# A change to a kernel

A Trainium2 kernel in raw Bass. Each change is traced through the code before it is run; then its result is given, and at the end why.

## The inputs

From the reference program:

~~~python
D_MODEL = 1024
BATCH = 1
SEQ = 256
DEPTH = 2
CTX_LEN = 256
GRID_W = 64
EPS = 1e-6
MLSTM_HEADS = 4
MLSTM_HEAD_DIM = D_MODEL // 8
MLSTM_WIDTH = MLSTM_HEADS * MLSTM_HEAD_DIM
MLSTM_CHUNK = 128
FORGET_BIAS = 4.0
SGU_GROUPS = 4
SGU_WIDTH = D_MODEL // 4
SGU_CHUNK = 128
CONV_WIDTH = D_MODEL // 4
CONV_K = 31
MIX_WIDTH = MLSTM_WIDTH + SGU_WIDTH + CONV_WIDTH
FFN_HIDDEN = int(math.ceil(8 * D_MODEL / 3 / 256)) * 256
Q_OFF = 0
K_OFF = MLSTM_WIDTH
V_OFF = 2 * MLSTM_WIDTH
O_OFF = 3 * MLSTM_WIDTH
GATE_OFF = 4 * MLSTM_WIDTH
SGU_OFF = GATE_OFF + 4 * MLSTM_HEADS
CONV_OFF = SGU_OFF + 2 * SGU_WIDTH
IN_COLS = CONV_OFF + 2 * CONV_WIDTH
HEAD_DIM = 64
N_HEADS = D_MODEL // HEAD_DIM
HEADS_A = N_HEADS // 2
HEADS_B = N_HEADS - HEADS_A
GQA_GROUP = 4
KV_A = HEADS_A // GQA_GROUP
KV_B = HEADS_B // GQA_GROUP
WINDOW = 128
Q_BLOCK = 128
HEADS_C = D_MODEL // (2 * HEAD_DIM)
FFN_HIDDEN_2 = ((8 * D_MODEL // 3 + 255) // 256) * 256
ROPE_THETA = 10000.0
NEG_INF = -1e30
def setup_inputs(seed=0):
    out = dict(first_inputs(seed))
    for name, value in second_inputs(seed + 1).items():
        if name != "x":
            out[name + "_2"] = value
    return out
def setup_inputs(seed=0):
    import zlib
    import numpy as np
    out = dict(_drawn_inputs(seed))
    spreads = {}
    factors = {'norm1_g': 5.265,
     'mlstm_g': 8.0,
     'sgu_ln_g': 8.0,
     'sgu_ln_b': 8.0,
     'sgu_b': 8.0,
     'conv_b': 8.0,
     'conv_ln_g': 8.0,
     'conv_ln_b': 8.0,
     'norm2_g': 6.511,
     'final_g': 2.76,
     'norm_mix_w_2': 8.0,
     'norm_ffn_w_2': 6.717,
     'ev_qn_a_2': 8.0,
     'ev_kn_a_2': 8.0,
     'ev_qn_b_2': 8.0,
     'ev_kn_b_2': 8.0,
     'ev_sink_a_2': 8.0,
     'od_qn_2': 8.0,
     'od_kn_2': 8.0,
     'od_lq1_2': 64.0,
     'od_lk1_2': 64.0,
     'od_lq2_2': 4.819,
     'od_lk2_2': 53.261,
     'od_subln_2': 64.0}
    for name, (base, spread) in spreads.items():
        noise = np.random.default_rng([zlib.crc32(name.encode()), seed]).standard_normal(out[name].shape)
        drawn = base * np.exp(spread * noise) if base else spread * noise
        out[name] = __import__('jax').numpy.asarray(drawn.astype(out[name].dtype))
    for name, factor in factors.items():
        out[name] = (out[name] * factor).astype(out[name].dtype)
    return out
~~~

## The kernel

This version passes the check below. Parts that the changes do not touch are left out, as marked.

~~~python
import math
import numpy as np
import concourse.bass as bass
from concourse import mybir
from concourse.alu_op_type import AluOpType as ALU
F32 = mybir.dt.float32
F32R = mybir.dt.float32r
ACT = mybir.ActivationFunctionType
AX = mybir.AxisListType
P = 128
D = 1024
KD = D // P
SEQ = 256
TOK = 2 * SEQ
TC = TOK // P
X, C = slice(0, SEQ), slice(SEQ, TOK)
EPS = 1e-6
GRID_W = 64
HEADS, HD = 4, 128
# ... lines 20 to 22 left out
SGU_COL = 4 * 512 + 16
HEAD_DIM = 64
SCALE = HEAD_DIM ** -0.5
NEG = -1e30
LAM_INIT = 0.8 - 0.6 * math.exp(-0.3)
SLOT = KD * 256
SLOTS = 4
# ... lines 30 to 41 stand in the diff
SIDES = 2
class Signal:
    def __init__(self, nc, name, parts):
        self.sem, self.begin, n = nc.alloc_semaphore(name), {}, 0
# ... lines 46 to 48 left out
    def at(self, part, i):
        return self.sem, self.begin[part] + i + 1
    def end(self, part):
        return self.sem, self.begin[part, "end"]
# ... lines 53 to 56 left out
class Plan:
# ... lines 58 to 63 left out
    def items(self):
        A = self.A
        self.item, self.proj, self.outp, self.gu, self.down = [], {}, {}, {}, {}
        def add(*a):
            self.item.append(Item(*a))
            return len(self.item) - 1
        for L in range(4):
            if L < 2:
                w = A["w_in"][L]
                columns = [SGU_COL + 256 * j for j in range(4)] + [256 * j for j in range(8)]
# ... lines 74 to 80 stand in the diff
            self.outp[L] = [add(w_out, 0, KD, 256 * j, 256) for j in range(4)]
            for part, pairs, row0, nk in ((0, range(6), 0, 12), (1, range(6, 11), 12, 10)):
# ... lines 83 to 90 left out
    def schedule(self):
        self.mod_steps, self.mod_turn, self.mod_end = {}, {}, {}
        self.load_before = {}
        places = [(("start", k), -1) for k in range(KD)]
        places += [(("proj", 0, e), self.proj[0][e // 2]) for e in range(24) if e % 3 < 2]
# ... lines 96 to 103 stand in the diff
            places += [(("down", L, 1, f), self.down[L, 1][f]) for f in down1]
        assert len(places) == 4 * 3 * KD
        for s, (place, g) in enumerate(places):
            self.mod_steps.setdefault(place, []).append(s)
            if s + SIDES < len(places) and s + SIDES >= KD:
                before = g + 6 if g >= 0 else SLOTS
                self.load_before.setdefault(before, []).append(s + SIDES)
# ... lines 111 to 117 stand in the diff
        nc = self.nc
        def sb(name, *shape):
            return nc.alloc_sbuf_tensor(name, list(shape), F32)
        self.ident, self.mean_d, self.mean_c = sb("ident", P, P), sb("mean_over_d", P, P), sb("mean_over_256", P, P)
        self.halves, self.swap = sb("mean_over_head_halves", P, P), sb("rope_swap", P, P)
        self.cos, self.sin = sb("cos", P, SEQ), sb("sin", P, SEQ)
        self.blocked, self.window = sb("blocked", P, 2, P), sb("window", P, 2, P)
        self.eps = sb("eps", P, 1)
# ... lines 126 to 138 left out
        self.sinks, self.nsinks = sb("sinks", P, 8), sb("minus_sinks", P, 8)
# ... lines 140 to 144 left out
        region = nc.sbuf_base + (-nc.sbuf_base) % 64
# ... lines 146 to 149 left out
        at = nc.alloc_sbuf_tensor_at
        self.yT = at("yT", [P, KD, TOK], F32, offset=y_at)
        self.gate_high = at("gate_weights_high", [P, KD, P], F32R, offset=y_at)
        self.gate_low = at("gate_weights_low", [P, KD, P], F32R, offset=y_at + KD * P * 4)
        self.big = at("big", [P, 24, TOK], F32, offset=region)
# ... lines 155 to 157 left out
        self.h_high = at("input_high", [P, KD, TOK], F32R, offset=scr_at + 2048 * 4)
        self.h_low = at("input_low", [P, KD, TOK], F32R, offset=scr_at + (2048 + KD * TOK) * 4)
        self.bank = [nc.alloc_psum_tensor(f"bank{b}", [P, 512], F32) for b in range(8)]
# ... lines 161 to 165 left out
        yT, big = self.yT, self.big
# ... lines 167 to 171 left out
        self.H, self.v_x, self.ks, self.Cst, self.hx, self.den, self.hb = self.cut(
            2048, (TC, HEADS * HD), (TC, HEADS, W1), (2, 3, HD), (2, 3, W1), (2, TC, W1), (2, TC), (TC, HD))
        spare = big[:, U_T:24, :]
# ... lines 175 to 186 stand in the diff
        for dims in shapes:
            n = int(np.prod(dims))
            assert at + n <= self.SCR, (at, n)
            a = self.scr[:, at:at + n]
            if len(dims) > 1:
                names = "abcd"[:len(dims)]
                a = a.rearrange(f"p ({' '.join(names)}) -> p {' '.join(names)}", **{x: d for x, d in zip(names, dims)})
            out.append(a)
            at += n
# ... lines 196 to 201 stand in the diff
        return self.scr[:, 0:TOK] if third == 0 else self.rs[:, :]
    def parts(self, g):
        it = self.item[g]
        return [w[:, g % 2, 0:it.k * it.c].rearrange("p (k c) -> p k c", k=it.k) for w in (self.w_high, self.w_low)]
    def signals(self):
        nc = self.nc
        def S(name, *parts):
            return Signal(nc, name, parts)
# ... lines 210 to 218 left out
        self.params_v, self.lam_exp = S("parameters_derived", (0, 9)), S("lambda_exponents", (0, 2))
# ... lines 220 to 235 left out
        self.norm_t, self.norm_high, self.norm_low = S("inputs_scaled", *normed), S("inputs_high", *normed), S("inputs_low", *normed)
        self.final_scaled = S("final_norm_applied", (0, 8))
        self.projected = S("projection_tiles_out", *((L, N_TILES[L]) for L in layers))
        self.y_high, self.y_low = S("mixed_high", *((L, 8) for L in layers)), S("mixed_low", *((L, 8) for L in layers))
# ... lines 240 to 243 left out
        two = range(2)
# ... lines 245 to 265 left out
        self.post_turned, self.y_made = S("mlstm_heads_turned", *((L, 4) for L in two)), S("mlstm_heads_out", *((L, 4) for L in two))
        att, tiles, units = (2, 3), {2: 10, 3: 16}, {2: 64, 3: 16}
        self.v_turned, self.v_tokens = S("values_turned", (2, 2), (3, 8)), S("values_out", (2, 2), (3, 8))
# ... lines 269 to 284 stand in the diff
        w = (m.A["w_mod"], m.A["mod_w_2"])[third // 6][third // 3 % 2]
        if s >= SIDES:
            sp.wait_ge(*m.stepped.at(0, s - SIDES))
        at = THIRD * (third % 3)
# ... lines 289 to 305 left out
    for L in range(2):
# ... lines 307 to 309 left out
def tensor_program(m, pe):
    bank, ident, xT, yT, big = m.bank, m.ident, m.xT, m.yT, m.big
    h_high, h_low = m.h_high, m.h_low
    def mm(o, w, r, start, stop, shared=False):
        return pe.matmul(o, w, r, start=start, stop=stop, skip_group_check=shared)
    def mm3(o, w, x, start, stop):
        mm(o, w[0], x[0], start, False)
        mm(o, w[0], x[1], False, False)
        return mm(o, w[1], x[0], False, stop)
    def turn(o, a):
        return pe.transpose(o, a, ident[0:a.shape[0], 0:a.shape[0]])
# ... lines 321 to 332 left out
    def mod_turn(third):
        picked = ident[:, :].rearrange("p (j r) -> p j r", j=4)[:, :, 0:2]
        rows = m.mod_rows(third)
# ... lines 336 to 339 left out
    def modulate(*place):
        if place in m.mod_turn:
            mod_turn(m.mod_turn[place])
        for s in m.mod_steps.get(place, ()):
            mod_step(s)
    def add_square(place, k, t, b=7):
        if place == "first":
            pe.wait_ge(*m.first_squared.at(0, k))
        else:
# ... lines 349 to 366 stand in the diff
        n = N_OUT[L]
        for e in range(8):
            projected_tile(L, e, n, lambda k: m.norm_low.at(("mix", L), 2 * k + 1))
# ... lines 370 to 455 left out
        units = [(h, d) for h in range(HEADS) for d in range(2)]
# ... lines 457 to 504 left out
    def mixer_out(L):
        n = N_OUT[L]
        per = n // SEQ
        for e in range(KD):
            g, t = m.outp[L][e // 2], e % 2
            hi, lo = m.parts(g)
            c = slice(t * P, (t + 1) * P)
            if e >= 4:
                pe.wait_ge(*m.added.at(("out", L), per * (e - 3) - 1))
            for k in range(KD):
# ... lines 515 to 521 stand in the diff
                add_square(("out", L), e - 1, slice(0, n))
            modulate("out", L, e)
        add_square(("out", L), KD - 1, slice(0, n))
    def hidden(L, pairs):
        n = N_OUT[L]
        per = n // SEQ
        for p in pairs:
            gate, up = m.gu[L, p]
            for t in range(2):
                f, c = 2 * p + t, slice(t * P, (t + 1) * P)
                for side, g in enumerate((gate, up)):
                    hi, lo = m.parts(g)
# ... lines 534 to 546 left out
    def down(L, part, place):
# ... lines 548 to 574 left out
    def to_tokens(L, i_, tile, b):
        for c in range(TC):
            i = turn(bank[b][:, c * P:(c + 1) * P], big[:, tile, c * P:(c + 1) * P])
        i.then_inc(m.v_turned.sem, 1)
    def norm_rope(L, tiles, sq):
        def summed(e):
            tile, n_ = tiles[e]
            pe.wait_ge(*m.head_sq.at(L, e))
            if e >= 2:
                pe.wait_ge(*m.head_root.at(L, 2 * (e - 2) + 1))
            mm(bank[e % 2][:, 0:n_], m.halves[:, :], sq[:, e % 2, 0:n_], True, True).then_inc(m.head_sum.sem, 1)
        def rotated(e):
            pe.wait_ge(*m.head_scaled.at(L, e))
            if e >= 2:
                pe.wait_ge(*m.rotated.at(L, 3 * (e - 2)))
            mm(bank[2 + e % 2][:, X], m.swap[:, :], big[:, tiles[e][0], X], True, True).then_inc(m.swapped.sem, 1)
        for e in range(len(tiles) + 2):
            if e < len(tiles):
                summed(e)
            if 2 <= e:
                rotated(e - 2)
            modulate("rope", L, e)
    def attend(L, units, Pb, PT, width):
        s_banks, t_banks, o_banks = (0, 1, 2, 7), (3, 4), (5, 6)
        maps = len(units[0]["maps"])
# ... lines 600 to 641 left out
    def from_tokens(L, o_tm, chunks):
        for k in range(KD):
            b = bank[4 + k % 4]
            if k >= 4:
                pe.wait_ge(*m.y_low.at(L, k - 4))
# ... lines 647 to 665 stand in the diff
        pe.wait_ge(*m.projected.end(L))
        norm_rope(L, odd_tiles(m), m.od_sq)
        pe.wait_ge(*m.rotated.end(L))
        for h in range(8):
            if h >= 4:
                pe.wait_ge(*m.v_tokens.at(L, h - 4))
            to_tokens(L, h, 16 + h, h % 4)
        pe.wait_ge(*m.v_tokens.end(L))
# ... lines 674 to 685 left out
    for L in range(2):
# ... lines 687 to 697 left out
    mixer_out(2)
    feed_forward(2)
# ... lines 700 to 722 stand in the diff
        key0=0, mask=None, sink=None, v=lambda c, h=h: m.od_v[:, h, c, :], out=m.od_o[:, tb, h * P:(h + 1) * P])
        for h in range(8) for tb in range(2)]
def vector_program(m, dve):
    bank, xT, yT, big, cols, rs = m.bank, m.xT, m.yT, m.big, m.cols, m.rs
    tt, ts, stt, column = dve.tensor_tensor, dve.tensor_scalar, dve.scalar_tensor_tensor, m.column
    def muladd(o, a, s, b, op0=ALU.mult, op1=ALU.add):
        return stt(out=o, in0=a, scalar=s, in1=b, op0=op0, op1=op1)
# ... lines 730 to 736 left out
    def next_weights(g):
        if g + 1 < len(m.item):
            low_weights(g + 1)
    def bias(third):
        l4, at = third // 3, 16 * (third % 3)
# ... lines 742 to 745 left out
    def modulate(*place):
        if place in m.mod_turn:
            bias(m.mod_turn[place])
    def gains(l4, which):
        at, s = ((N1, 8), (N2, 32))[which]
# ... lines 751 to 754 left out
    def normed(which, L, n, place, also=None):
# ... lines 756 to 766 left out
        for i in range(KD * per):
            k, v = i // per, i % per
            t = slice(v * SEQ, (v + 1) * SEQ)
            if k >= 2:
                dve.wait_ge(*m.norm_low.at(part, i - 2 * per))
            muladd(m.t_[:, k % 2, t], xT[:, k, t], m.coef[:, which, v, k:k + 1], rs[:, t], ALU.mult, ALU.mult).then_inc(m.norm_t.sem, 1)
# ... lines 773 to 776 left out
    def rest_of_parameters():
        dve.wait_ge(*m.tables_in.end(0))
        dve.wait_ge(*m.columns_in.end(0))
# ... lines 780 to 786 stand in the diff
            tt(m.lamv[:, 4, :], m.lamv[:, 2 * n, :], m.lamv[:, 2 * n + 1, :], ALU.mult).then_inc(m.params_v.sem, 1)
            dve.wait_ge(*m.params_v.at(0, 3 + 2 * n))
            dve.tensor_reduce(m.lams[:, n:n + 1], m.lamv[:, 4, :], AX.X, ALU.add).then_inc(m.params_v.sem, 1)
        dve.wait_ge(*m.lam_exp.end(0))
        tt(m.lams[:, 4:5], m.lams[:, 3:4], m.lams[:, 2:3], ALU.subtract).then_inc(m.params_v.sem, 1)
        dve.wait_ge(*m.params_v.at(0, 7))
        ts(m.lams[:, 5:6], m.lams[:, 4:5], LAM_INIT, None, ALU.subtract).then_inc(m.params_v.sem, 1)
# ... lines 794 to 815 left out
    def maxima(L, steps):
# ... lines 817 to 843 left out
        gain = column(L_TAB[L], (SL_G, CL_G)[which], 2)
# ... lines 845 to 854 left out
        y_, ps = yT[:, 4 + j, 0:n], bank[7][:, 0:n]
# ... lines 856 to 864 left out
        rows = SEQ // GRID_W
# ... lines 866 to 874 left out
        out, n, before = [], 2, [1] * len(chains_)
# ... lines 876 to 891 left out
        for o, i_, t, before, at in taps:
# ... lines 893 to 995 left out
        units = [(h, d) for h in range(HEADS) for d in range(2)]
# ... lines 997 to 1069 left out
    def to_tokens(L, i, o, b):
        dve.wait_ge(*m.v_turned.at(L, i))
        dve.tensor_copy(o, bank[b][:, :].rearrange("p (c q) -> p c q", c=TC)).then_inc(m.v_tokens.sem, 1)
    def norm_rope(L, tiles, gain_of, r_, t1):
        def scaled(e):
            tile, n_ = tiles[e]
            x = big[:, tile, 0:n_]
            dve.wait_ge(*m.head_root.at(L, 2 * e + 1))
            muladd(x, x, gain_of(tile), r_[:, e % 3, 0:n_], ALU.mult, ALU.mult).then_inc(m.head_scaled.sem, 1)
        def rotated(e):
            xx = big[:, tiles[e][0], X]
            dve.wait_ge(*m.swapped.at(L, e))
            tt(t1[:, e % 2, :], bank[2 + e % 2][:, X], m.sin[:, :], ALU.mult).then_inc(m.rotated.sem, 1)
            tt(xx, xx, m.cos[:, :], ALU.mult).then_inc(m.rotated.sem, 1)
            dve.wait_ge(*m.rotated.at(L, 3 * e + 1))
            tt(xx, xx, t1[:, e % 2, :], ALU.add).then_inc(m.rotated.sem, 1)
        for e in range(len(tiles) + 2):
            if 1 <= e <= len(tiles):
                scaled(e - 1)
            if 2 <= e:
                rotated(e - 2)
            modulate("rope", L, e)
    def attend(L, units, Pb, PT, st, width):
        maps = len(units[0]["maps"])
# ... lines 1094 to 1137 left out
        def product(e):
            u, b = units[e], bank[o_banks[e % 2]]
            dve.wait_ge(*m.att_prod.at(L, e))
            if maps == 1:
                dve.wait_ge(*m.att_norm.at(L, 2 * e + 1 if e < 32 else 64 + e - 32))
# ... lines 1143 to 1145 left out
            i.then_inc(m.att_out.sem, 1)
        for e in range(len(units) + 3):
            if e < len(units):
                scores(e)
            if 2 <= e < len(units) + 2:
# ... lines 1151 to 1168 stand in the diff
        dve.wait_ge(*m.att_out.end(L))
        ts(sq, ov, 2.0 ** -40, 2.0 ** 60, ALU.mult, ALU.min).then_inc(m.sub_v.sem, 1)
        dve.wait_ge(*m.sub_v.at(L, 0))
        ts(sq, sq, -2.0 ** 60, None, ALU.max).then_inc(m.sub_v.sem, 1)
        dve.wait_ge(*m.sub_v.at(L, 1))
        tt(sq, sq, sq, ALU.mult).then_inc(m.sub_v.sem, 1)
        dve.wait_ge(*m.sub_v.at(L, 2))
        dve.tensor_reduce(ms, sq, AX.X, ALU.add).then_inc(m.sub_v.sem, 1)
        dve.wait_ge(*m.sub_v.at(L, 3))
        ts(ok, ms, 3.4028235e38 * 2.0 ** -80, 2.0 ** -40, ALU.is_le, ALU.mult).then_inc(m.sub_v.sem, 1)
# ... lines 1179 to 1218 left out
    for L in range(2):
# ... lines 1220 to 1233 left out
def scalar_program(m, act):
    bank, xT, yT, big, cols, rs = m.bank, m.xT, m.yT, m.big, m.cols, m.rs
    F, column = act.activation, m.column
    def ln_exp_tables():
        act.preload_act_table_set("natural_log_exp_and_others")
# ... lines 1239 to 1247 left out
    def next_weights(g):
        if g + 1 < len(m.item):
            high_weights(g + 1)
# ... lines 1251 to 1253 left out
    def modulate(*place):
        if place not in m.mod_end:
            return
        third = m.mod_end[place]
        act.wait_ge(*m.stepped.at(0, KD * third + KD - 1))
        F(m.mod_rows(third), m.mod_bank(third)[:, :], ACT.Copy).then_inc(m.mod_out.sem, 1)
        if third == 5:
            condition(1)
# ... lines 1262 to 1282 left out
        g_, a, bias = m.r1[0:64, :], m.r2[0:64, :], column(L_TAB[L], B_GATE)
# ... lines 1284 to 1289 left out
        F(a, a, ACT.Exp, scale=-1.0).then_inc(m.gate_act.sem, 1)
        act.wait_ge(*m.gate_act.at(L, 3))
        F(a, a, ACT.Ln, bias=m.orow[:, 0:1]).then_inc(m.gate_act.sem, 1)
# ... lines 1293 to 1306 left out
    def layer_norm(L, which, part, n):
# ... lines 1308 to 1314 left out
        elif part == 1:
# ... lines 1316 to 1319 left out
            F(m.ln_r[:, 0:n], m.ln_r[:, 0:n], ACT.Exp, scale=-0.5).then_inc(m.ln_s.sem, 1)
        else:
            bias = column(L_TAB[L], (SL_B, CL_B)[which], 2)
            for j in range(2):
                act.wait_ge(*m.ln_v.at(L, 4 * which + 2 + j))
                o = yT[:, 6 + j, 0:n] if which else x[:, j, 0:n]
                F(o, x[:, j, 0:n], ACT.Silu if which else ACT.Identity, bias=bias[:, j:j + 1]).then_inc(m.ln_s.sem, 1)
    def sgu_tokens(L, j, n):
# ... lines 1328 to 1336 stand in the diff
        if L == 1:
            act.wait_ge(*m.norm_low.end(("mix", 1)))
            act.dma_start(xT[:, :, C], m.A["p_ctx_2"]).then_inc(m.context_in.sem, 16)
# ... lines 1340 to 1395 left out
        F(ms, ms, ACT.Ln, bias=m.eps[:, :], scale=1.0 / HD).then_inc(m.post_s.sem, 1)
        act.wait_ge(*m.post_s.at(L, 4))
        F(ms, ms, ACT.Exp, scale=-0.5).then_inc(m.post_s.sem, 1)
# ... lines 1399 to 1429 left out
    def down(L, part, after=None):
# ... lines 1431 to 1449 left out
    def norm_rope(L, tiles, sq, r_, finished=None):
        ln_exp_tables()
        def squares(e):
            tile, n_ = tiles[e]
            if e >= 2:
                act.wait_ge(*m.head_sum.at(L, e - 2))
            act.wait_ge(*m.projected.at(L, tile))
            F(sq[:, e % 2, 0:n_], big[:, tile, 0:n_], ACT.Square).then_inc(m.head_sq.sem, 1)
        def root(e):
            n_ = tiles[e][1]
            act.wait_ge(*m.head_sum.at(L, e))
            if e >= 3:
                act.wait_ge(*m.head_scaled.at(L, e - 3))
            F(r_[:, e % 3, 0:n_], bank[e % 2][:, 0:n_], ACT.Ln, bias=m.eps[:, :]).then_inc(m.head_root.sem, 1)
            act.wait_ge(*m.head_root.at(L, 2 * e))
            F(r_[:, e % 3, 0:n_], r_[:, e % 3, 0:n_], ACT.Exp, scale=-0.5).then_inc(m.head_root.sem, 1)
        for e in range(len(tiles) + 2):
            if e < len(tiles):
                squares(e)
            if 1 <= e <= len(tiles):
                root(e - 1)
            if 2 <= e and finished:
                finished(e - 2, tiles[e - 2][0])
            modulate("rope", L, e)
    def attend(L, units, Pb, PT, st):
        maps = len(units[0]["maps"])
# ... lines 1476 to 1488 left out
                    F(t[:, 3:4], m.sinks[:, u["sink"]:u["sink"] + 1], ACT.Exp, bias=t[:, 1:2]).then_inc(m.att_sink.sem, 1)
        def turned(e):
            nk = TOK - units[e]["key0"]
            if e % 2:
                act.wait_ge(*m.att_turned.at(L, e))
                if e >= 3:
                    act.wait_ge(*m.att_prod.at(L, e - 3))
                F(PT[:, e % 3, 0:nk], bank[4][:, 0:nk], ACT.Copy).then_inc(m.att_pt_s.sem, 1)
        for e in range(len(units) + 2):
            if e < len(units):
# ... lines 1499 to 1523 stand in the diff
            if e % 2 == 0:
                next_weights(m.proj[L][e // 2])
# ... lines 1526 to 1549 left out
    for L in range(2):
# ... lines 1551 to 1582 left out
    swap = np.zeros((P, P), f)
# ... lines 1584 to 1602 left out
def packed(inputs):
    i = inputs
    f = np.float32
    rows = np.zeros((6, P, P), f)
# ... lines 1607 to 1609 left out
    for at, a in ((0, i["c"]), (8, i["c_ctx"]), (16, i["c_2"]), (24, i["c_ctx_2"]), (FINAL_G, i["final_g"])):
# ... lines 1611 to 1614 left out
        for at, a in ((B_MOD, i["b_mod"]), (N1, i["norm1_g"]), (N2, i["norm2_g"]), (M_G, i["mlstm_g"]), (SL_G, i["sgu_ln_g"]),
                      (SL_B, i["sgu_ln_b"]), (C_B, i["conv_b"]), (CL_G, i["conv_ln_g"]), (CL_B, i["conv_ln_b"])):
# ... lines 1617 to 1619 left out
        for kind, to in enumerate((0, 64, 32, 96)):
            rows[t, B_GATE, to:to + 4] = b_in[2048 + 4 * kind:2052 + 4 * kind]
        t = 4 + l
        for at, a in ((B_MOD, i["mod_b_2"]), (N1, i["norm_mix_w_2"]), (N2, i["norm_ffn_w_2"])):
            put(t, at, a[l])
    for t, at, a in ((4, QN_A, "ev_qn_a_2"), (4, KN_A, "ev_kn_a_2"), (4, QN_B, "ev_qn_b_2"), (4, KN_B, "ev_kn_b_2"),
# ... lines 1626 to 1631 stand in the diff
        "p_columns": np.ascontiguousarray(rows.transpose(2, 0, 1)),
        "p_sgu_wT": np.ascontiguousarray(i["sgu_w"].transpose(3, 0, 1, 2)),
# ... lines 1634 to 1654 left out
~~~

## The check

Each version is built for the chip and then run in the instruction-level simulator with its race detector on. The run must end, and the outputs must be finite and agree with the reference within bounds. A version can fail by a data race, a semaphore race, a deadlock, NaN or inf, wrong values, a read of memory that it has not written, or a refusal by the build. The simulator fills memory that was never written with NaN and refuses most reads of bytes that still belong to an earlier tile.

## Change 1, to the kernel above

~~~diff
--- before.py
+++ after.py
@@ -30,12 +30,15 @@
 HUGE = 3.0e38
 B_MOD, N1, N2 = 0, 48, 56
 B_QKVO, B_SC, M_G, SL_G, SL_B, C_B, CL_G, CL_B, B_GATE = 64, 80, 88, 92, 94, 96, 98, 100, 102
-QN_A, KN_A, QN_B, KN_B, SUB = 64, 65, 66, 67, 68
+QN_A, KN_A, QN_B, KN_B, SUB, SINK = 64, 65, 66, 67, 68, 69
 FINAL_G = 32
 G_TAB, CW_TAB, L_TAB = 0, 1, (2, 3, 4, 5)
 Q_T, K_T, V_T, O_T, U_T, SV_T, CA_T, CG_T = 0, 4, 8, 12, 16, 18, 20, 22
 N_OUT = (TOK, SEQ, TOK, SEQ)
 N_TILES = (24, 24, 12, 24)
+EVEN_TILES = (4, 5, 10, 11, 0, 1, 2, 3, 6, 7, 8, 9)
+EVEN_NORMED = (0, 2, 4, 5, 6, 7, 8, 9, 10, 11)
+GROUPS, PAIRS, LINKS = 4, 6, 6
 STEPS = ((2, 3, 0, 1), (3, 2, 1, 0))
 G_, W_, E_, KW_ = (0, 0), (0, 64), (1, 0), (1, 64)
 THIRD = 2048
@@ -74,7 +77,7 @@
                 w_out, w_gu, w_down = A["w_out"][L], A["w_gu"][L], A["w_down"][L]
             else:
                 w = A[("ev_w_in_2", "od_w_in_2")[L - 2]][0]
-                columns = [256 * j for j in range(N_TILES[L] // 2)]
+                columns = [256 * j for j in ((2, 5, 0, 1, 3, 4) if L == 2 else range(N_TILES[L] // 2))]
                 w_out = A[("ev_w_out_2", "od_w_out_2")[L - 2]][0]
                 w_gu, w_down = A["ffn_w_in_2"][L - 2], A["ffn_w_out_2"][L - 2]
             self.proj[L] = [add(w, 0, KD, c, 256) for c in columns]
@@ -96,8 +99,7 @@
         for L, down0, down1 in ((0, range(0, 8, 2), range(6)), (2, (0, 4), ())):
             if L == 2:
                 places += [(("mlstm", 1, e), self.proj[1][-1]) for e in range(1, 9)]
-                places += [(("proj", 2, e), self.proj[2][e // 2]) for e in range(1, 12, 2)]
-                places += [(("rope", 2, e), self.proj[2][-1]) for e in (0, 4)]
+                places += [(("proj", 2, e), self.proj[2][e // 2]) for e in range(8)]
             places += [(("hidden", L, f), self.gu[L, f // 2][1]) for f in range(12)]
             places += [(("down", L, 0, f), self.down[L, 0][f]) for f in down0]
             places += [(("hidden", L, f), self.gu[L, f // 2][1]) for f in range(12, 22)]
@@ -111,7 +113,7 @@
             if s % KD == KD - 1:
                 self.mod_end[place] = s // KD
         turns = [("proj", 0, 11), ("proj", 0, 23), ("hidden", 0, 8), ("down", 0, 0, 7), ("hidden", 0, 20), ("down", 0, 1, 6),
-                 ("mlstm", 1, 9), ("rope", 2, 8), ("hidden", 2, 8), ("hidden", 2, 14), ("down", 2, 1, 0)]
+                 ("mlstm", 1, 9), ("proj", 2, 9), ("hidden", 2, 8), ("hidden", 2, 14), ("down", 2, 1, 0)]
         for third, place in enumerate(turns):
             self.mod_turn[place] = third + 1
     def memory(self):
@@ -175,12 +177,21 @@
         self.k_tm = spare[:, 0:4, :].rearrange("p c (h q) -> p c h q", h=HEADS)
         self.E, self.sT = spare[:, 4:6, :], spare[:, 6:8, :]
         self.post_sq, self.post_ms = self.cut(2048 + TC * HEADS * HD, (TC * HEADS, HD), (TC * HEADS,))
-        self.kd, self.ev_v, self.ev_sq, self.ev_r, self.ev_t1, self.ev_P, self.ev_PT, self.ev_st = self.cut(
-            0, (2, 2, TOK), (2, TC, P), (2, TOK), (3, TOK), (2, SEQ), (4, 1, TOK), (3, TOK), (8, 1, 6))
+        self.kd, self.ev_v = self.cut(0, (2, TOK), (2, TC, P))
+        self.ev_sq, self.ev_r, self.ev_t1 = yT[:, 2:4, :], yT[:, 4:7, :], yT[:, 7, :].rearrange("p (b n) -> p b n", b=2)
+        self.rec = big[:, 12, :]
+        self.shift = big[:, 13, :].rearrange("p (b r) -> p b r", b=TC)
+        self.shift_rows = at("shift_rows", [P, 2, TOK], F32R, offset=region + 14 * TOK * 4)
+        self.pick = at("shift_pick", [P, 4, P], F32R, offset=region + 16 * TOK * 4)
+        small = big[:, 17, :]
+        self.maxima = small[:, 0:16].rearrange("p (b j) -> p b j", b=TC)
+        self.least = small[:, 16:32].rearrange("p (b j) -> p b j", b=TC)
+        self.ones = small[:, 160:224]
+        self.PT = big[:, 18:24, :].rearrange("p (b a) n -> p b a n", b=3)
+        self.sink_rows, = self.cut(2048 + 6 * TOK, (2, TOK))
         self.od_sq, self.od_r, self.od_t1 = self.cut(0, (2, TOK), (3, TOK), (2, SEQ))
         self.od_v, self.od_P, self.od_PT, self.od_st = self.cut(0, (8, TC, P), (4, 2, TOK), (3, TOK), (8, 2, 6))
         self.sub_sq, self.sub_ms, self.sub_ok = self.cut(0, (16, P), (16,), (16,))
-        self.ev_o = yT[:, :, :].rearrange("p (c a) n -> p c (a n)", a=2)
         self.od_o = yT[:, 0:4, :].rearrange("p (c a) n -> p c (a n)", a=2)
     def cut(self, at, *shapes):
         out = []
@@ -196,6 +207,9 @@
         return out
     def column(self, table, at, n=1):
         return self.cols[:, table, at:at + n]
+    def even_key(self, a, kv, half):
+        ps = slice(64 * half, 64 * half + 64)
+        return self.big[ps, (4, 10)[a], :] if half == kv else self.kd[ps, a, :]
     def mod_bank(self, third):
         return self.bank[(4, 5, 4, 5, 4, 5, 4, 4, 4, 5, 4, 5)[third]]
     def mod_rows(self, third):
@@ -269,16 +283,22 @@
         self.head_sq, self.head_sum = S("head_squares", *((L, tiles[L]) for L in att)), S("head_squares_summed", *((L, tiles[L]) for L in att))
         self.head_root, self.head_scaled = S("head_roots", *((L, 2 * tiles[L]) for L in att)), S("heads_scaled", *((L, tiles[L]) for L in att))
         self.swapped, self.rotated = S("pairs_swapped", *((L, tiles[L]) for L in att)), S("heads_rotated", *((L, 3 * tiles[L]) for L in att))
-        self.keys_spread = S("keys_spread", (2, 8))
-        self.att_scores, self.att_max = S("attention_scores", (2, 64), (3, 32)), S("attention_maxima", (2, 128), (3, 64))
-        self.att_exp = S("attention_exponentials", (2, 64), (3, 32))
-        self.att_sink = S("attention_sinks", (2, 32))
-        self.att_norm = S("attention_factors", (2, 32 * 2 + 32), (3, 16 * 5))
-        self.att_turned = S("attention_turned", *((L, units[L]) for L in att))
-        self.att_pt_s, self.att_pt_v = S("attention_turned_out_by_scalar", (2, 32), (3, 8)), S("attention_turned_out_by_vector", (2, 32), (3, 8))
-        self.att_prod, self.att_out = S("attention_products", *((L, units[L]) for L in att)), S("attention_out", *((L, units[L]) for L in att))
+        self.keys_spread, self.even_set = S("keys_spread", (2, 4)), S("even_constants_set", (0, 4))
+        self.even_scores, self.even_max = S("even_score_pairs", (0, GROUPS * PAIRS)), S("even_maxima", (0, 2 * GROUPS * PAIRS))
+        self.even_shift, self.even_turned = S("even_shifts", (0, 2 * GROUPS)), S("even_shifts_turned", (0, GROUPS))
+        self.shift_high, self.shift_low, self.even_sink = S("even_shifts_high", (0, GROUPS)), S("even_shifts_low", (0, 2 * GROUPS)), S(
+            "even_sinks", (0, 2))
+        self.even_logits, self.even_exp = S("even_logits", (0, GROUPS * LINKS)), S("even_exponentials", (0, 2 * GROUPS * LINKS))
+        self.even_prod, self.even_rec, self.even_y = S("even_products", (0, GROUPS * LINKS)), S("even_reciprocals", (0, 2 * GROUPS)), S(
+            "even_normalised", (0, 2 * GROUPS))
+        self.att_scores, self.att_max = S("attention_scores", (3, 32)), S("attention_maxima", (3, 64))
+        self.att_exp = S("attention_exponentials", (3, 32))
+        self.att_norm = S("attention_factors", (3, 16 * 5))
+        self.att_turned = S("attention_turned", (3, units[3]))
+        self.att_pt_s, self.att_pt_v = S("attention_turned_out_by_scalar", (3, 8)), S("attention_turned_out_by_vector", (3, 8))
+        self.att_prod, self.att_out = S("attention_products", (3, units[3])), S("attention_out", (3, units[3]))
         self.sub_v, self.sub_s = S("sub_norm_steps", (3, 10)), S("sub_norm_root", (3, 1))
-        self.o_turned, self.o_scaled = S("attention_out_turned", (2, 8), (3, 8)), S("attention_out_scaled", (3, 8))
+        self.o_turned, self.o_scaled = S("attention_out_turned", (3, 8)), S("attention_out_scaled", (3, 8))
 def sync_program(m, sp):
     def step(s):
         third, k = divmod(s, KD)
@@ -349,18 +369,18 @@
             pe.wait_ge(*m.squared.at(place, k))
         slot = (m.slot_of[place] + k) % 4
         mm(bank[b][:, t], m.mean_d[:, :], yT[:, 2 + slot, t], k == 0, k == KD - 1).then_inc(m.square_added.sem, 1)
-    def projected_tile(L, e, n, ready):
+    def projected_tile(L, e, n, ready, banks=4):
         g, t = m.proj[L][e // 2], e % 2
         hi, lo = m.parts(g)
         c = slice(t * P, (t + 1) * P)
-        if e >= 4:
-            pe.wait_ge(*m.projected.at(L, e - 4))
+        if e >= banks:
+            pe.wait_ge(*m.projected.at(L, e - banks))
         for k in range(KD):
             if t == 0 and k in (0, KD // 2):
                 weights(g, k // (KD // 2))
             if e == 0:
                 pe.wait_ge(*ready(k))
-            i = mm3(bank[e % 4][:, 0:n], (hi[:, k, c], lo[:, k, c]), (h_high[:, k, 0:n], h_low[:, k, 0:n]), k == 0, k == KD - 1)
+            i = mm3(bank[e % banks][:, 0:n], (hi[:, k, c], lo[:, k, c]), (h_high[:, k, 0:n], h_low[:, k, 0:n]), k == 0, k == KD - 1)
         i.then_inc(m.tile_done.sem, 1)
         modulate("proj", L, e)
     def mlstm_projection(L):
@@ -515,7 +535,7 @@
                 if t == 0 and k in (0, KD // 2):
                     weights(g, k // (KD // 2))
                 if e == 0:
-                    pe.wait_ge(*m.y_low.at(L, k))
+                    pe.wait_ge(*m.y_low.at(L, 2 * (k // 2) + 1 if L == 2 else k))
                 i = mm3(bank[e % 4][:, 0:n], (hi[:, k, c], lo[:, k, c]), (h_high[:, k, 0:n], h_low[:, k, 0:n]), k == 0, k == KD - 1)
             i.then_inc(m.tile_done.sem, 1)
             if e:
@@ -647,19 +667,133 @@
             for j in range(chunks):
                 i = turn(b[:, j * P:(j + 1) * P], o_tm[:, j, k * P:(k + 1) * P])
             i.then_inc(m.o_turned.sem, 1)
+    def even_tokens(i):
+        pe.wait_ge(*m.projected.at(2, 2 * i + 1))
+        if i:
+            pe.wait_ge(*m.head_root.at(2, 0))
+        for c in range(TC):
+            o = turn(bank[6 - i][:, c * P:(c + 1) * P], big[:, (5, 11)[i], c * P:(c + 1) * P])
+        o.then_inc(m.v_turned.sem, 1)
+    def even_head_sums(i):
+        pe.wait_ge(*m.head_sq.at(2, i))
+        if i in (1, 2):
+            pe.wait_ge(*m.v_tokens.at(2, i - 1))
+        if i >= 2:
+            pe.wait_ge(*m.head_root.at(2, 2 * (i - 2)))
+        mm(bank[5 + i % 2][:, :], m.halves[:, :], m.ev_sq[:, i % 2, :], True, True).then_inc(m.head_sum.sem, 1)
+    def even_swap(i):
+        tile = EVEN_TILES[EVEN_NORMED[i]]
+        pe.wait_ge(*m.head_scaled.at(2, i))
+        if i:
+            pe.wait_ge(*m.rotated.at(2, 3 * (i - 1)))
+        mm(bank[7][:, X], m.swap[:, :], big[:, tile, X], True, True).then_inc(m.swapped.sem, 1)
+    def even_scores(g, p):
+        a, kv, t, kind = g // 2, g % 2, p // 3, p % 3
+        tile = 6 * a + 2 * kv + t
+        n = PAIRS * g + p
+        if n:
+            pe.wait_ge(*m.even_max.at(0, 2 * n - 1))
+        if g and p == 0:
+            pe.wait_ge(*m.shift_low.at(0, 2 * g - 1))
+            if g <= 2:
+                pe.wait_ge(*m.even_sink.at(0, g - 1))
+        for half in range(2):
+            ps, b, key = slice(64 * half, 64 * half + 64), bank[2 + half], m.even_key(a, kv, half)
+            if kind < 2:
+                i = mm(b[:, :], big[ps, tile, kind * P:(kind + 1) * P], key, True, a == 1, shared=True)
+            else:
+                for c in range(2):
+                    i = mm(b[:, c * SEQ:(c + 1) * SEQ], big[ps, tile, (2 + c) * P:(3 + c) * P], key[:, C], True, True)
+        if a == 0 and kind < 2:
+            at = (1 - kind) * P
+            for half in range(2):
+                i = mm(bank[2 + half][:, at:at + P], ident[:, :], m.window[:, kind, :], False, True, shared=True)
+        i.then_inc(m.even_scores.sem, 1)
+    def even_turn(g):
+        pe.wait_ge(*m.even_shift.at(0, 2 * g + 1))
+        for c in range(TC):
+            i = mm(bank[2][:, c * P:(c + 1) * P], m.shift[:, c, :], ident[:, :], True, True)
+        i.then_inc(m.even_turned.sem, 1)
+    def even_logits(s):
+        g, i = divmod(s, LINKS)
+        a, kv, c, t = g // 2, g % 2, i if i < 4 else i - 2, X if i < 4 else C
+        if s:
+            pe.wait_ge(*m.even_exp.at(0, 2 * s - 1))
+        for half in range(2):
+            ps = slice(64 * half, 64 * half + 64)
+            mm(bank[half][:, :].rearrange("p (t q) -> p t q", t=2), m.even_key(a, kv, half)[:, c * P:(c + 1) * P],
+               big[ps, 6 * a + 2 * kv:6 * a + 2 * kv + 2, t], True, False, shared=True)
+        if a == 0 and i < 2:
+            for half in range(2):
+                mm(bank[half][:, :].rearrange("p (t q) -> p t q", t=2)[:, :, (1 - c) * P:(2 - c) * P], ident[:, :],
+                   m.window[:, c, :].unsqueeze(1).to_broadcast([P, 2, P]), False, False, shared=True)
+        if i == 0:
+            pe.wait_ge(*m.shift_low.at(0, 2 * g + 1))
+        for u in range(2):
+            for half in range(2):
+                ps = slice(64 * half, 64 * half + 36)
+                o = mm(bank[half][:, u * SEQ:(u + 1) * SEQ], m.pick[ps, 2 * u + half, :], m.shift_rows[ps, g % 2, t], False,
+                       u == 1, shared=True)
+        o.then_inc(m.even_logits.sem, 1)
+    def even_product(s):
+        g, i = divmod(s, LINKS)
+        a, kv, c, t = g // 2, g % 2, i if i < 4 else i - 2, X if i < 4 else C
+        n = 2 * g + (i >= 4)
+        num, den = bank[4 + 2 * (n % 2)], bank[5 + 2 * (n % 2)]
+        first, last = i in (0, 4), i in (3, 5)
+        if first and n >= 2:
+            pe.wait_ge(*m.even_y.at(0, n - 2))
+        pe.wait_ge(*m.even_exp.at(0, 2 * s + 1))
+        for half in range(2):
+            o = slice(64 * half, 64 * half + 64)
+            mm(num[o, :], m.ev_v[:, a, c, 64 * kv:64 * kv + 64], m.PT[:, s % 3, half, :], first, last, shared=True)
+        for half in range(2):
+            o = slice(64 * half, 64 * half + 64)
+            z = mm(den[o, :], m.ones, m.PT[:, s % 3, half, :], first, last and a == 1, shared=True)
+        if last and a == 0:
+            pe.wait_ge(*m.even_sink.at(0, kv))
+            for u in range(2):
+                for half in range(2):
+                    o = slice(64 * half, 64 * half + 64)
+                    z = mm(den[o, u * SEQ:(u + 1) * SEQ], ident[0:4, 2 * u + half:2 * u + half + 1].to_broadcast([4, 64]),
+                           m.sink_rows[0:4, kv, t], False, u == 1, shared=True)
+        z.then_inc(m.even_prod.sem, 1)
+    def even_projection(L):
+        for e in range(14):
+            if e < 12:
+                projected_tile(L, e, TOK, lambda k: m.norm_low.at(("mix", L), 2 * k + 1), 2)
+            if e in (2, 4):
+                even_tokens(e // 2 - 1)
+            if 1 <= e and e - 1 in EVEN_NORMED:
+                even_head_sums(EVEN_NORMED.index(e - 1))
+            if 2 <= e and e - 2 in EVEN_NORMED:
+                even_swap(EVEN_NORMED.index(e - 2))
+            if 7 <= e < 13:
+                if e == 7:
+                    pe.wait_ge(*m.keys_spread.at(L, 1))
+                if e in (7, 10):
+                    pe.wait_ge(*m.rotated.at(L, 3 * (2 + (e - 7) // 3) + 2))
+                even_scores(0, e - 7)
     def even_mixer(L):
-        for e in range(12):
-            projected_tile(L, e, TOK, lambda k: m.norm_low.at(("mix", L), 2 * k + 1))
+        even_projection(L)
         pe.wait_ge(*m.projected.end(L))
-        for a, vt in enumerate((5, 11)):
-            to_tokens(L, a, vt, 6 + a)
-        norm_rope(L, even_tiles(m), m.ev_sq)
+        pe.wait_ge(*m.even_set.end(0))
+        even_turn(0)
         pe.wait_ge(*m.keys_spread.end(L))
         pe.wait_ge(*m.rotated.end(L))
-        pe.wait_ge(*m.v_tokens.end(L))
-        attend(L, even_units(m), m.ev_P, m.ev_PT, HEAD_DIM)
-        pe.wait_ge(*m.att_out.end(L))
-        from_tokens(L, m.ev_o, TC)
+        n = GROUPS * LINKS
+        for s in range(n + 1):
+            g, i = divmod(s, LINKS)
+            if s < n:
+                even_logits(s)
+            if g + 1 < GROUPS and i < 3:
+                even_scores(g + 1, 2 * i)
+            if s:
+                even_product(s - 1)
+            if g + 1 < GROUPS and i < 3:
+                even_scores(g + 1, 2 * i + 1)
+            elif g + 1 < GROUPS and i == 4:
+                even_turn(g + 1)
     def odd_mixer(L):
         for e in range(24):
             projected_tile(L, e, SEQ if e < 8 else TOK, lambda k: m.norm_low.at(("mix", L), 2 * k + 1))
@@ -700,23 +834,8 @@
     odd_mixer(3)
     mixer_out(3)
     feed_forward(3)
-def even_tiles(m):
-    return [(t, TOK) for t in (4, 0, 1, 2, 3, 10, 6, 7, 8, 9)]
 def odd_tiles(m):
     return [(t, SEQ if t < 8 else TOK) for t in range(16)]
-def even_units(m):
-    units = []
-    for a in range(2):
-        for h in range(8):
-            kv, half, tile = h // 4, h % 2, 6 * a + h // 2
-            ps = slice(64 * half, 64 * half + 64)
-            for tb in range(TC):
-                units.append(dict(
-                    maps=[(m.big[ps, tile, tb * P:(tb + 1) * P], m.kd[ps, a, kv, :])], key0=0 if tb < 2 else SEQ,
-                    mask=((1 - tb) * P, tb) if a == 0 and tb < 2 else None, sink=h if a == 0 else None,
-                    v=lambda c, a=a, kv=kv: m.ev_v[:, a, c, 64 * kv:64 * kv + 64],
-                    out=m.ev_o[:, tb, (8 * a + h) * 64:(8 * a + h + 1) * 64]))
-    return units
 def odd_units(m):
     return [dict(
         maps=[(m.big[64 * a:64 * a + 64, h, tb * P:(tb + 1) * P], m.big[64 * a:64 * a + 64, 8 + h, :]) for a in range(2)],
@@ -780,7 +899,7 @@
         for l in range(2):
             k_bias = cols[:, L_TAB[l], B_QKVO + 4:B_QKVO + 8]
             ts(k_bias, k_bias, HD ** -0.5, None, ALU.mult).then_inc(m.params_v.sem, 1)
-        ts(m.nsinks[:, :], m.sinks[:, :], -1.0, None, ALU.mult).then_inc(m.params_v.sem, 1)
+        ts(m.nsinks[:, :], m.sinks[:, :], -1.0 / SCALE, None, ALU.mult).then_inc(m.params_v.sem, 1)
         for n in range(2):
             if n:
                 dve.wait_ge(*m.params_v.at(0, 4))
@@ -1151,18 +1270,99 @@
                 turned(e - 2)
             if 3 <= e:
                 product(e - 3)
+    def even_scaled(i, L=2):
+        tile = EVEN_TILES[EVEN_NORMED[i]]
+        gain = column(L_TAB[L], QN_A if tile < 4 else KN_A if tile == 4 else QN_B if tile < 10 else KN_B)
+        dve.wait_ge(*m.head_root.at(L, 2 * i + 1))
+        muladd(big[:, tile, :], big[:, tile, :], gain, m.ev_r[:, i % 3, :], ALU.mult, ALU.mult).then_inc(m.head_scaled.sem, 1)
+    def even_rotated(i, L=2):
+        xx, t1 = big[:, EVEN_TILES[EVEN_NORMED[i]], X], m.ev_t1[:, i % 2, :]
+        dve.wait_ge(*m.swapped.at(L, i))
+        tt(t1, bank[7][:, X], m.sin[:, :], ALU.mult).then_inc(m.rotated.sem, 1)
+        tt(xx, xx, m.cos[:, :], ALU.mult).then_inc(m.rotated.sem, 1)
+        dve.wait_ge(*m.rotated.at(L, 3 * i + 1))
+        tt(xx, xx, t1, ALU.add).then_inc(m.rotated.sem, 1)
+    def even_maximum(g, p):
+        t, kind = p // 3, p % 3
+        dve.wait_ge(*m.even_scores.at(0, PAIRS * g + p))
+        if g:
+            dve.wait_ge(*m.even_shift.at(0, 2 * g - 2))
+        for half in range(2):
+            j = 2 * t + half
+            if kind < 2:
+                i = dve.tensor_reduce(m.maxima[:, kind, j:j + 1], bank[2 + half][:, :], AX.X, ALU.max)
+            else:
+                i = dve.tensor_reduce(m.maxima[:, 2:4, j:j + 1].rearrange("p b j -> p (b j)"),
+                                      bank[2 + half][:, :].rearrange("p (b n) -> p b n", b=2), AX.X, ALU.max)
+            i.then_inc(m.even_max.sem, 1)
+    def even_shift(g):
+        a, kv = g // 2, g % 2
+        dve.wait_ge(*m.even_max.at(0, 2 * PAIRS * (g + 1) - 1))
+        if g:
+            dve.wait_ge(*m.even_turned.at(0, g - 1))
+        if a == 0:
+            sinks = m.nsinks[:, 4 * kv:4 * kv + 4].unsqueeze(1).to_broadcast([P, TC, 4])
+            muladd(m.least, m.maxima, -1.0, sinks, ALU.mult, ALU.min).then_inc(m.even_shift.sem, 1)
+        else:
+            ts(m.least, m.maxima, -1.0, None, ALU.mult).then_inc(m.even_shift.sem, 1)
+        dve.wait_ge(*m.even_shift.at(0, 2 * g))
+        dve.tensor_copy(m.shift.rearrange("p b (r j) -> p b r j", r=4)[:, :, :, 0:4],
+                        m.least.unsqueeze(2).to_broadcast([P, TC, 4, 4])).then_inc(m.even_shift.sem, 1)
+    def even_shift_low(g):
+        dve.wait_ge(*m.shift_high.at(0, g))
+        for ps in (slice(32, 36), slice(96, 100)):
+            r = m.shift_rows[ps, g % 2, :]
+            tt(r, bank[2][ps, :], r.bitcast(F32), ALU.subtract).then_inc(m.shift_low.sem, 1)
+    def even_normalised(n, L=2):
+        g, t = n // 2, (X, C)[n % 2]
+        k, b = slice(2 * g, 2 * g + 2), 4 + 2 * (n % 2)
+        dve.wait_ge(*m.even_prod.at(0, LINKS * g + (5 if n % 2 else 3)))
+        dve.reciprocal(m.rec, bank[b + 1][:, :]).then_inc(m.even_rec.sem, 1)
+        dve.wait_ge(*m.even_rec.at(0, n))
+        two = lambda x: x.rearrange("p (t q) -> p t q", t=2)
+        tt(yT[:, k, t], two(bank[b][:, :]), two(m.rec), ALU.mult).then_inc(m.even_y.sem, 1)
+        dve.wait_ge(*m.y_high.at(L, n))
+        tt(m.h_low[:, k, t], yT[:, k, t], m.h_high[:, k, t].bitcast(F32), ALU.subtract).then_inc(m.y_low.sem, 1)
+    def even_projection(L):
+        for e in range(14):
+            if e < 12 and e % 2 == 0:
+                next_weights(m.proj[L][e // 2])
+            if e in (2, 4):
+                to_tokens(L, e // 2 - 1, m.ev_v[:, e // 2 - 1, :, :], 7 - e // 2)
+            if 1 <= e and e - 1 in EVEN_NORMED:
+                even_scaled(EVEN_NORMED.index(e - 1))
+            if 2 <= e and e - 2 in EVEN_NORMED:
+                even_rotated(EVEN_NORMED.index(e - 2))
+            if 7 <= e < 13:
+                even_maximum(0, e - 7)
+            if e == 12:
+                even_shift(0)
+            modulate("proj", L, e)
     def even_mixer(L):
         normed(0, L, TOK, "final", "context")
-        for j in range(6):
-            next_weights(m.proj[L][j])
-        for a in range(2):
-            to_tokens(L, a, m.ev_v[:, a, :, :], 6 + a)
-        gain_of = lambda t: column(L_TAB[L], QN_A if t < 4 else KN_A if t == 4 else QN_B if t < 10 else KN_B)
-        norm_rope(L, even_tiles(m), gain_of, m.ev_r, m.ev_t1)
-        attend(L, even_units(m), m.ev_P, m.ev_PT, m.ev_st, HEAD_DIM)
-        for k in range(KD):
-            dve.wait_ge(*m.y_high.at(L, k))
-            tt(m.h_low[:, k, :], bank[4 + k % 4][:, :], m.h_high[:, k, :].bitcast(F32), ALU.subtract).then_inc(m.y_low.sem, 1)
+        dve.memset(m.shift, 0.0).then_inc(m.even_set.sem, 1)
+        dve.memset(m.ones, 1.0).then_inc(m.even_set.sem, 1)
+        for at in (0, 64):
+            rows = slice(at, at + 36)
+            tt(m.pick[rows, :, :], m.ident[rows, at:at + 4].unsqueeze(2).to_broadcast([36, 4, P]),
+               m.ident[rows, at + 32:at + 36].unsqueeze(2).to_broadcast([36, 4, P]), ALU.add).then_inc(m.even_set.sem, 1)
+        dve.wait_ge(*m.even_set.at(0, 0))
+        even_projection(L)
+        even_shift_low(0)
+        n = GROUPS * LINKS
+        for s in range(n + 1):
+            g, i = divmod(s, LINKS)
+            ahead = g + 1 < GROUPS
+            if ahead and i < 3:
+                even_maximum(g + 1, 2 * i)
+            if s and i in (0, 4):
+                even_normalised(2 * g if i == 4 else 2 * g - 1)
+            if ahead and i < 3:
+                even_maximum(g + 1, 2 * i + 1)
+            if ahead and i == 3:
+                even_shift(g + 1)
+            if ahead and i == 4:
+                even_shift_low(g + 1)
     def sub_norm(L):
         sq, ms, ok = m.sub_sq, m.sub_ms, m.sub_ok
         ov = m.od_o.rearrange("p c (h q) -> p (c h) q", q=P)
@@ -1328,9 +1528,9 @@
         nch = n // P
         act.wait_ge(*m.sgu_turned.at(L, j))
         F(m.sgu_tm[:, j, 0:nch, :], bank[6][:, 0:n].rearrange("p (c q) -> p c q", c=nch), ACT.Copy).then_inc(m.sgu_tokens.sem, 1)
-    def projected_tile(L, e, f, o, n, **k):
+    def projected_tile(L, e, f, o, n, banks=4, **k):
         act.wait_ge(*m.tile_done.at(0, m.item[m.proj[L][e // 2]].first_tile + e % 2))
-        F(o, bank[e % 4][:, 0:n], f, **k).then_inc(m.projected.sem, 1)
+        F(o, bank[e % banks][:, 0:n], f, **k).then_inc(m.projected.sem, 1)
     def mlstm_projection(L):
         n, tab = N_OUT[L], L_TAB[L]
         normed(0, L, TOK)
@@ -1499,25 +1699,66 @@
                 scores(e)
             if 2 <= e:
                 turned(e - 2)
+    def even_root(i, L=2):
+        r = m.ev_r[:, i % 3, :]
+        act.wait_ge(*m.head_sum.at(L, i))
+        if i >= 3:
+            act.wait_ge(*m.head_scaled.at(L, i - 3))
+        F(r, bank[5 + i % 2][:, :], ACT.Ln, bias=m.eps[:, :]).then_inc(m.head_root.sem, 1)
+        act.wait_ge(*m.head_root.at(L, 2 * i))
+        F(r, r, ACT.Exp, scale=-0.5).then_inc(m.head_root.sem, 1)
+    def spread_keys(a, L=2):
+        act.wait_ge(*m.rotated.at(L, 3 * a + 2))
+        for half in range(2):
+            F(m.kd[64 * half:64 * half + 64, a, :], big[64 - 64 * half:128 - 64 * half, (4, 10)[a], :],
+              ACT.Copy).then_inc(m.keys_spread.sem, 1)
+    def even_exponential(s):
+        act.wait_ge(*m.even_logits.at(0, s))
+        if s >= 3:
+            act.wait_ge(*m.even_prod.at(0, s - 3))
+        for half in range(2):
+            F(m.PT[:, s % 3, half, :], bank[half][:, :], ACT.Exp, scale=SCALE).then_inc(m.even_exp.sem, 1)
+    def even_shift_rows(g):
+        act.wait_ge(*m.even_turned.at(0, g))
+        F(m.shift_rows[:, g % 2, :], bank[2][:, :], ACT.Copy).then_inc(m.shift_high.sem, 1)
+        if g < 2:
+            F(m.sink_rows[0:4, g, :], bank[2][0:4, :], ACT.Exp, scale=SCALE,
+              bias=column(L_TAB[2], SINK + g)[0:4]).then_inc(m.even_sink.sem, 1)
+    def even_cut(n, L=2):
+        k, t = slice(2 * (n // 2), 2 * (n // 2) + 2), (X, C)[n % 2]
+        act.wait_ge(*m.even_y.at(0, n))
+        F(m.h_high[:, k, t], yT[:, k, t], ACT.Copy).then_inc(m.y_high.sem, 1)
+    def even_projection(L):
+        for e in range(13):
+            if e < 12:
+                if e % 2 == 0:
+                    next_weights(m.proj[L][e // 2])
+                projected_tile(L, e, ACT.Copy, big[:, EVEN_TILES[e], :], TOK, banks=2)
+            if e in EVEN_NORMED:
+                i = EVEN_NORMED.index(e)
+                if i >= 2:
+                    act.wait_ge(*m.head_sum.at(L, i - 2))
+                act.wait_ge(*m.projected.at(L, e))
+                F(m.ev_sq[:, i % 2, :], big[:, EVEN_TILES[e], :], ACT.Square).then_inc(m.head_sq.sem, 1)
+            if e - 1 in EVEN_NORMED:
+                even_root(EVEN_NORMED.index(e - 1))
+            if e in (3, 5):
+                spread_keys(e // 2 - 1)
+            modulate("proj", L, e)
     def even_mixer(L):
         normed(0, L, TOK)
-        for e in range(12):
-            if e % 2 == 0:
-                next_weights(m.proj[L][e // 2])
-            projected_tile(L, e, ACT.Copy, big[:, e, :], TOK)
-            modulate("proj", L, e)
-        def spread_keys(e, tile):
-            if tile in (4, 10):
-                act.wait_ge(*m.rotated.at(L, 3 * e + 2))
-                for h in range(2):
-                    for half in range(2):
-                        F(m.kd[64 * half:64 * half + 64, tile // 10, h, :], big[64 * h:64 * h + 64, tile, :],
-                          ACT.Copy).then_inc(m.keys_spread.sem, 1)
-        norm_rope(L, even_tiles(m), m.ev_sq, m.ev_r, spread_keys)
-        attend(L, even_units(m), m.ev_P, m.ev_PT, m.ev_st)
-        for k in range(KD):
-            act.wait_ge(*m.o_turned.at(L, k))
-            F(m.h_high[:, k, :], bank[4 + k % 4][:, :], ACT.Copy).then_inc(m.y_high.sem, 1)
+        ln_exp_tables()
+        even_projection(L)
+        even_shift_rows(0)
+        n = GROUPS * LINKS
+        for s in range(n + 1):
+            g, i = divmod(s, LINKS)
+            if s < n:
+                even_exponential(s)
+            if s and i in (0, 4):
+                even_cut(2 * g if i == 4 else 2 * g - 1)
+            if g + 1 < GROUPS and i == 4:
+                even_shift_rows(g + 1)
     def odd_mixer(L):
         normed(0, L, TOK)
         for e in range(24):
@@ -1626,6 +1867,7 @@
                      (5, QN_A, "od_qn_2"), (5, KN_A, "od_kn_2")):
         put(t, at, np.concatenate([i[a][0], i[a][0]]))
     put(5, SUB, i["od_subln_2"][0])
+    rows[4, SINK:SINK + 2, 0:4] = i["ev_sink_a_2"][0].reshape(2, 4)
     lam = np.stack([i[a][0] for a in ("od_lq1_2", "od_lk1_2", "od_lq2_2", "od_lk2_2")])
     halves = np.repeat(i["sgu_b"].reshape(2, 2, 2, P), 64, axis=2)
     return {
~~~

### Trace

1. Hunks in order.
 - Constants: `SINK` column 69, `EVEN_TILES`, `EVEN_NORMED`, `GROUPS, PAIRS, LINKS = 4, 6, 6`.
 - Plan: layer 2 projects columns in block order (2,5,0,1,3,4); eight modulation steps sit at `("proj", 2, 0..7)`, the turn at `("proj", 2, 9)`.
 - Memory: `kd` and `ev_v` in scratch 0..2047; `ev_sq`, `ev_r`, `ev_t1` in yT tiles 2..7; `rec`, `shift`, `shift_rows`, `pick`, small, `PT` in big tiles 12..23; `sink_rows` over `h_high` tiles 6..7.
 - Signals: new even ones; `att_*` keep layer 3 only.
 - Tensor: projection with 2 banks, tokens (6, 5), head sums (5, 6), swap (7), scores (2, 3), logits (0, 1), products (4..7).
 - Vector: `nsinks` divided by SCALE, maxima, shifts, normalisation.
 - Scalar: roots, key copies, exponentials, cuts.
 - Packing: sinks into table 4, columns 69 and 70.

2. Order of tiles. Blocks 2,5,0,1,3,4 give tiles 4,5,10,11,0,1,2,3,6,7,8,9, which is `EVEN_TILES`. `EVEN_NORMED` skips positions 1 and 3, tiles 5 and 11, the values. It has ten entries, matching `tiles` of 10 for layer 2.

3. Modulation. Thirds: start 8 plus 16 give thirds 0..2, layer 0 gives 32 steps (3..6), mlstm gives third 7, the eight new places give third 8. `mod_bank(8)` is bank 4, which no projection-time job uses. The scalar copy is at e=7, the turn at e=9, the bias at e=9. Bank 4 is next written by `even_product(0)`, behind `even_shift`, which follows the bias in the vector queue (strict FIFO, as the Trainium skill's TensorE page says). The lines inside `mod_turn` and `bias` are left out. Nothing printed conflicts.

4. Can the projection deadlock? PE e=1 sums head 0 after ACT squares it at e=0. ACT roots at e=1, DVE scales at e=1, PE swaps at e=2, DVE rotates at e=2, ACT spreads keys at e=3. Tokens(0) at e=2 uses bank 6; `even_head_sums(1)` uses 6 and waits `v_tokens` 0. Tokens(1) at e=4 uses bank 5 after `head_root.at(2, 0)`; sum 2 reuses 5 after `v_tokens` 1. DVE's `7 - e // 2` is 6, then 5: it matches.
 Middle trip e=7: PE sums i=4, swaps i=3, then scores(0,0) wait `keys_spread` 2 and `rotated` 9, given by DVE at e=6. DVE takes its maximum at e=7. PE e=10 needs the low weights DVE makes at the top of e=8, after that maximum. Last: PE e=12 sums i=9, ACT e=12 roots it, DVE scales it at e=12, PE e=13 swaps, DVE e=13 rotates. No cycle.

5. Banks 2 and 3. Does each score pair overwrite an unread one? `even_max.at(0, 2 * n - 1)` covers both reductions. `even_turn(0)` overwrites bank 2 after `even_shift`, itself after 12 maxima. Scores(g,0) wait `shift_low.at(0, 2 * g - 1)`, and for g of 1 and 2 also `even_sink`. Closed.
 ACT's sink exponential may run while DVE's `even_shift_low` reads the same bank. Is that a collision? ACT touches partitions 0..3; DVE 32..35 and 96..99: quadrants 0, 1 and 3. The Trainium skill's PSUM page states that different quadrants of one bank run clean. ACT's full copy ends before `shift_high` lets DVE in. No conflict by the stated rule.

6. Shift arithmetic. The copy writes columns 32r+0..3 of each block; others are the memset zeros, ordered by `even_set.at(0, 0)`. After the turn, rows 0..3, 32..35, 64..67, 96..99 hold the four shifts and the rest are zero. ACT writes all 128 rows; DVE replaces rows 32.. and 96.. by remainders. `pick` rows at+j and at+32+j are 1, so K=36 from 0 or 64 adds high plus low. Every read byte of `pick` and `shift_rows` is written first; PE waits `even_set.end(0)`.
 `shift_rows` alternates by g%2. Group g+1 is written after a turn issued behind the logits that used the other parity. Maxima: kinds 0 and 1 fill blocks 0 and 1, kind 2 fills 2 and 3, for j of 0..3: all sixteen are written.

7. Written-bits. Logits: one start per bank over 512 columns, then mask and shift with start False. Products: half 0 starts quadrants 0 and 1, half 1 quadrants 2 and 3, each with all 512 columns, so neither clears the other. Kind 2 starts twice in one bank, but neither piece accumulates later, and clearing bits keeps data. Row tiles 0 and 64 go to different banks.

8. Mask transposed? Logits put keys on partitions: key block c, query block 1-c, using `window[:, c, :]`. Formerly query block tb used `window[:, tb, :]` against key block 1-tb. For a two-sided window of 128, block 0 forbids column beyond row, and the transpose of block 1 is the same pattern. The lines that build `window` are left out; WINDOW is 128, so this fits the reference's symmetric case.

9. Sinks. `nsinks` is -sink/SCALE and scores are raw, so `least` bounds both and exp(SCALE*least+sink) is at most about 1. Column index j=2t+half matches head 4kv+j; packing reshapes to (2,4) in rows 0..3. `even_sink.at(0, kv)` equals group g for a=0. The denominator holds at least one term near 1, so the reciprocal stays finite.

10. Overlays. `sink_rows` over `h_high` 6..7: written after `even_turned(0)`, behind every projection matmul; last read by group 1 products; `even_cut(6)` rewrites it after `even_y` 6. yT tiles 2..7: roots and squares end before `rotated.end`, and yT tiles 2,3 are first rewritten for group 1. The scratch ends at 6144, below the 6160 that `post_ms` already needs.

11. Main loop. s=0: logits(0), scores(1,0), scores(1,1); DVE takes maxima 0 and 1. s=4: logits(4), product(3), turn(1) after DVE's `even_shift(1)` at i=3; ACT cuts y 0, then copies bank 2; DVE normalises 0, waits `y_high` 0, then lows. No cycle. s=12: product(12) at s=13 is n=4, waiting `even_y` 2, made at DVE's i=4 of group 1. s=24: product(23), normalised(7), cut(7). Bank pair n%2 is protected by `even_y.at(0, n - 2)`. Counts: 24 logits, 48 exponentials, 8 each of y, high and low. `mixer_out` waits 2*(k//2)+1, the second half of each pair of tiles.

12. Output place. Group g, tile t, half: head 8a+4kv+2t+half goes to tile 2g+t, partitions 64*half: right. `kd` half 0 holds rows 64..127 and is used when half differs from kv: right.

13. Weighing. No fault survives. The riskiest new access is the pair of reads of bank 2 in step 5, closed by `slice(32, 36), slice(96, 100)` against `bank[2][0:4, :]` and by the wait on `even_sink`. Residual risk lies in left-out lines and the builder's view of the size-one regrouping in `even_maximum`. The forecast is a pass.

Verdict before the run: it passes the check (chance of passing: 77 in 100).

### Result

The version passed the check. It also gave the right result on a Trainium2 chip.

## Why change 1 passed

A near version failed with a data race:

~~~text
PsumBankConflict: PSUM bank conflict (core 0): PE WRITE(bank7) and the earlier DVE READ(bank7) both use PSUM bank 7, partitions 0-31, and nothing orders them: the earlier instruction is DVE instruction #1177 and engine PE is only synchronized with DVE instructions through #1176.
Prior Instruction I-15064 : DVE TensorTensor wait:S[pairs_swapped]>=3 out=[dt.float32@yT_49_set+3584:[[4096, 128], [1, 256]]] in=[dt.float32@bank7_set:[[512, 128], [1, 256]], dt.float32@sin_set:[[256, 128], [1, 256]]] op=AluOpType.mult  update:S[heads_rotated]++1
[cut]
~~~

From that version to this one (the hunks that bear on the fault; 9 others are left out):

~~~diff
--- before.py
+++ after.py
@@ -684,8 +685,7 @@
         tile = EVEN_TILES[EVEN_NORMED[i]]
         pe.wait_ge(*m.head_scaled.at(2, i))
-        if i >= 2:
-            pe.wait_ge(*m.rotated.at(2, 3 * (i - 2)))
-        at = SEQ * (i % 2)
-        mm(bank[7][:, at:at + SEQ], m.swap[:, :], big[:, tile, X], True, True).then_inc(m.swapped.sem, 1)
+        if i:
+            pe.wait_ge(*m.rotated.at(2, 3 * (i - 1)))
+        mm(bank[7][:, X], m.swap[:, :], big[:, tile, X], True, True).then_inc(m.swapped.sem, 1)
     def even_scores(g, p):
         a, kv, t, kind = g // 2, g % 2, p // 3, p % 3
@@ -1277,7 +1278,6 @@
     def even_rotated(i, L=2):
         xx, t1 = big[:, EVEN_TILES[EVEN_NORMED[i]], X], m.ev_t1[:, i % 2, :]
-        at = SEQ * (i % 2)
         dve.wait_ge(*m.swapped.at(L, i))
-        tt(t1, bank[7][:, at:at + SEQ], m.sin[:, :], ALU.mult).then_inc(m.rotated.sem, 1)
+        tt(t1, bank[7][:, X], m.sin[:, :], ALU.mult).then_inc(m.rotated.sem, 1)
         tt(xx, xx, m.cos[:, :], ALU.mult).then_inc(m.rotated.sem, 1)
         dve.wait_ge(*m.rotated.at(L, 3 * i + 1))
~~~

The place that could break most easily is bank 7, where every head's rotary swap lands. In `even_swap`, the wait `pe.wait_ge(*m.rotated.at(2, 3 * (i - 1)))` holds swap i until the first `rotated` increment of head i-1. That increment is attached to the multiply that reads `bank[7][:, X]`, so the bank has been read before PE writes it. In the other direction DVE waits `swapped.at(L, i)`.

The near version put alternate heads in the two halves of the bank, `at = SEQ * (i % 2)`, and waited only for `3 * (i - 2)`. Its message names a DVE multiply with `wait:S[pairs_swapped]>=3`, which is head 2, reading bank 7 at its start. PE was synchronized one DVE instruction short of it. The PE write is not printed with an id; it is likely swap 3, whose `rotated` wait reached only head 1's read. Its `head_scaled` wait reached the scaling of head 3, which the printed DVE order puts just before head 2's multiply; that is likely #1176.

The columns are disjoint, but the rule, from the message and from the Trainium skill's PSUM page, is per bank and 32-partition quadrant, not per address. That page measures a TensorE write against a VectorE read there as an error with wrong data, so the near fault could matter on a chip, where the two accesses overlap in time (not run). The new version gives up the half-bank overlap and waits one head later.

The trace in hindsight. The forecast was right, but no step decided the place the near version broke. Step 1 lists "swap (7)" and step 4 runs the swaps only for deadlock; bank 7's reuse against DVE's read was never tested. Step 5 applied the quadrant rule soundly to bank 2.

Step 6 is false in "a turn issued behind the logits that used the other parity". Turn g+1 comes at i = 4, before group g's logits at i = 5, which use the other parity. The bytes rewritten have g+1's own parity, last read by group g-1, whose logits are all issued earlier, so the ordering holds.

Step 3 rested on the unseen `mod_turn` and `bias`, step 8 on the unseen `window`. The pass settles both doubts, and step 13's about regrouping, for this build.

To carry over. When a change lets two engines alternate halves of one PSUM bank, check that each TensorE write waits for the latest read of that bank and quadrant, not for the last read of the same columns.
